# A change to a kernel

A Trainium2 kernel in raw Bass. Each change is traced through the code before it is run; then its result is given, and at the end why.

## The inputs

From the reference program:

~~~python
D_MODEL = 1024
BATCH = 1
SEQ = 512
DEPTH = 1
PLE_DIM = 256
EPS = 1e-6
GLA_HEADS = 4
GLA_DK = D_MODEL // 2 // GLA_HEADS
GLA_DV = D_MODEL // GLA_HEADS
GLA_RANK = 16
GLA_TAU = 16.0
GLA_CHUNK = 64
GLA_QK_W = GLA_HEADS * GLA_DK
GLA_V_W = GLA_HEADS * GLA_DV
ATT_GROUPS = ((128, 1), (512, 4), (2048, 16))
ATT_HEADS_PER_GROUP = 4
ATT_HEAD_DIM = 128
N_ATT_GROUPS = len(ATT_GROUPS)
N_ATT_HEADS = N_ATT_GROUPS * ATT_HEADS_PER_GROUP
ATT_W = ATT_HEADS_PER_GROUP * ATT_HEAD_DIM
ATT_BLOCK = 128
REL_BUCKETS = 32
REL_MAX_DIST = 2048
D_FF = 4 * D_MODEL
NEG_INF = -1e30
SPLIT_SIZES = (GLA_QK_W, GLA_QK_W, GLA_V_W, GLA_V_W, GLA_RANK,
               N_ATT_GROUPS * 3 * ATT_W, 2 * D_MODEL)
IN_COLS = sum(SPLIT_SIZES)
DEPTH_2 = 2
CHUNK = 64
A_HEADS = 4
A_WIDTH = D_MODEL
A_HEAD_DIM = A_WIDTH // A_HEADS
CONV_WIDTH = 4
B_HEADS = 8
B_WIDTH = D_MODEL
B_HEAD_DIM = B_WIDTH // B_HEADS
SB_BLOCK = 128
POOL_WINDOWS = (2, 4, 8, 16)
C_GROUPS = len(POOL_WINDOWS)
def setup_inputs(seed=0):
    out = dict(first_inputs(seed))
    for name, value in second_inputs(seed + 1).items():
        if name != "x":
            out[name + "_2"] = value
    return out
def setup_inputs(seed=0):
    import zlib
    import numpy as np
    out = dict(_drawn_inputs(seed))
    spreads = {}
    factors = {'ln1': 2.82,
     'b_a': 2.754,
     'gla_gn': 5.937,
     'ln3': 200.0,
     'post_norm_g_2': 2.889,
     'bias_i_2': 64.0,
     'head_norm_g_2': 4.201,
     'ln2': 7.067,
     'p': 3.075,
     'w_pp': 3.098,
     'w_pg': 4.45}
    for name, (base, spread) in spreads.items():
        noise = np.random.default_rng([zlib.crc32(name.encode()), seed]).standard_normal(out[name].shape)
        drawn = base * np.exp(spread * noise) if base else spread * noise
        out[name] = __import__('jax').numpy.asarray(drawn.astype(out[name].dtype))
    for name, factor in factors.items():
        out[name] = (out[name] * factor).astype(out[name].dtype)
    return out
~~~

## The kernel

This version passes the check below. Parts that the changes do not touch are left out, as marked.

~~~python
from contextlib import ExitStack
import numpy as np
import concourse.bass as bass
from concourse import mybir
F32 = mybir.dt.float32
F32R = mybir.dt.float32r
U32 = mybir.dt.uint32
ACT = mybir.ActivationFunctionType
ALU = mybir.AluOpType
AX = mybir.AxisListType.X
P = 128
SEQ = 512
MT = SEQ // P
D = 1024
KD = D // P
NCOL = 512
RING = 8
EPS = 1e-6
NEG = -1e30
GLA_HEADS, GLA_DK, GLA_DV, GLA_RANK, GLA_TAU, CHUNK = 4, 128, 256, 16, 16.0, 64
NCH = SEQ // CHUNK
ATT_HEADS, HD = 4, 128
ATT_GROUPS = ((128, 1), (512, 4), (2048, 16))
REL_BUCKETS, REL_MAX_DIST = 32, 2048
D_FF, PLE = 4 * D, 256
LSTM_HEADS, LSTM_HD, CONV = 4, 256, 4
SB_HEADS = 8
POOL_WINDOWS = (2, 4, 8, 16)
POOL_PAD = 16
C_WIDTH = 2 * D
DIAG = (3 * P - 1, 2 * P - 1, 2 * P - 1)
DIAG_AT = (0, DIAG[0], DIAG[0] + DIAG[1])
KEYS = (2 * P, P, P)
# ... lines 34 to 48 left out
def pool_edges():
    t = np.arange(POOL_PAD) + 1
    return np.stack([w / np.minimum(t, w) for w in POOL_WINDOWS]).astype(np.float32)
class Slab:
    def __init__(self, name, sources, banks):
        self.name, self.sources, self.banks = name, sources, banks
        self.n = len(sources)
    def phys(self, c):
        return 1 if self.name == "lstm_f" else c % 4
def plan_slabs(W):
    slabs = []
    def slab(name, w, col, row=0, rows=D, banks=MT):
        slabs.append(Slab(name, [w[row + k * P:row + (k + 1) * P, col:col + NCOL] for k in range(rows // P)], banks))
    def narrow(w, col):
        return [w[b * 512:(b + 1) * 512, col:col + P].rearrange("(k p) c -> p k c", p=P) for b in range(2)]
# ... lines 64 to 88 left out
    def up(g):
        slab("mlp_up", W["w_mlp1"], g * NCOL)
    def down(g):
        for i in range(2):
            slab("mlp_down", W["w_mlp2"], i * NCOL, row=g * NCOL, rows=NCOL)
# ... lines 94 to 119 left out
    for i in range(2):
        slab("even_out1", W["w_out_ab_2"], i * NCOL, row=D)
    for i in range(4):
        slab("odd_z", w_c, C_WIDTH + i * NCOL)
    def pool_in(g):
        slab("pool_in", w_c, g * NCOL)
    def pool_mix(g):
        slab("pool_mix", W["pool_w_2"], 0, row=g * NCOL, rows=NCOL)
# ... lines 128 to 136 left out
    first = bank0 = used0 = 0
    filled = [0] * 4
    for at, s in enumerate(slabs):
        s.at, s.first, s.bank0, s.used0, s.end = at, first, bank0, used0, bank0 + s.banks
        s.need = []
        for c in range(s.banks):
# ... lines 143 to 149 left out
def two_blocks(nc, W, out):
    slabs = plan_slabs(W)
    by_name = {}
# ... lines 153 to 157 left out
    with ctx:
        def sb(name, shape, dt=F32):
            return ctx.enter_context(nc.sbuf_tensor(name, shape, dt))
        def sem(name):
            return ctx.enter_context(nc.semaphore(name))
# ... lines 163 to 171 left out
        ARENA = 22560
# ... lines 173 to 198 left out
        proj = ctx.enter_context(nc.psum_tensor("proj", [P, 4, 512], F32))
        work = ctx.enter_context(nc.psum_tensor("work", [P, 4, 512], F32))
        def view(at, *shape):
            n = int(np.prod(shape))
            assert at + n <= ARENA, (at, shape)
            v = arena[:, at:at + n]
            names = "abc"[:len(shape)]
            if len(shape) == 1:
                return v
            return v.rearrange(f"p ({' '.join(names)}) -> p {' '.join(names)}", **{c: k for c, k in zip(names, shape)})
# ... lines 209 to 252 left out
        post_row = [view(16384, D), view(17408, D)]
        odd_z = view(0, 16, SEQ)
        PADDED = POOL_PAD + SEQ
        pool_raw, pool_sum, pooled = view(8192, 4, PADDED), view(10304, 2, PADDED), view(12800, 4, SEQ)
        diag_dram = [nc.dram_tensor(f"bias_diag{g}", (4, P * DIAG[g]), F32, kind="Internal") for g in range(3)]
        LN1, LN2, LN3, PRE, GN, HN, BA, PS, CONV_AT = 0, 8, 16, 24, 40, 48, 56, 60, 76
        params_loaded, x_loaded = sem("params_loaded"), [sem(f"x_loaded{m}") for m in range(MT)]
        consts_ready = sem("consts_ready")
# ... lines 261 to 304 left out
        def counted(fills):
            at, out_ = 0, {}
            for name, n in fills:
                out_[name] = at
                at += n
            return out_
        ACT_AT = counted([("ln1", 8), ("gla", 8), ("mix", 8), ("ln2", 8), ("ln3", 8), ("pre0", 8), ("yb", 8),
                          ("pre1", 8), ("mixa", 8)])
        AUX_AT = counted([("att", 4), ("mlp", 4 * (D_FF // NCOL)), ("p", 2), ("ya", 8), ("pool", 16), ("mixb", 8)])
        TURN_AT = counted([("ln1", 8), ("gla", 8), ("ln2", 8), ("p", 2), ("ln3", 8), ("pre0", 8), ("ya", 8), ("yb", 8),
                           ("pre1", 8)])
        NORM = {name: n for n, name in enumerate(("ln1", "ln2", "ln3", "pre0", "pre1"))}
        SUMS_AT = counted([("ln1", 1), ("ln2", 1), ("ln3", 1), ("ln_f", 1), ("post0", MT), ("post1", MT)])
        ALL = slice(0, MT)
        def tile(m):
            return slice(m, m + 1)
        SUMS2_AT = {"pre0": 0, "pre1": 1}
        def end(name, which=-1):
            return by_name[name][which].end
        def aux(tile):
            hi, lo = (aux0_hi, aux0_lo) if tile < 4 else (aux1_hi, aux1_lo)
            return hi[:, tile % 4, :], lo[:, tile % 4, :]
        def tile_of(pair):
            return {"act": lambda k: (act_hi[:, k, :], act_lo[:, k, :]), "aux0": aux, "aux1": lambda k: aux(k + 4),
                    "aux": aux}[pair]
        def wait_used(eng, block):
            s, j = blocks[block]
            if j == s.n - 1:
                eng.wait_ge(proj_full, s.end)
            else:
                eng.wait_ge(block_used, s.used0 + j + 1)
        SB_UNITS = SB_HEADS * MT
        SB_STEPS = SB_UNITS + 2
        def spread(group, n):
            todo = [(s, j) for s in group for j in range(s.n)]
            return [todo[len(todo) * i // n:len(todo) * (i + 1) // n] for i in range(n)]
# ... lines 341 to 345 left out
        LOOP_TURNS = 3
        LOOP_SLABS = slabs[first_up.at:first_up.at + 6]
        LOOP_BLOCKS = sum(s.n for s in LOOP_SLABS)
        LOOP_BANKS = sum(s.banks for s in LOOP_SLABS)
        LOOP_USED = sum(s.n - 1 for s in LOOP_SLABS)
        block = ctx.enter_context(nc.Block())
        @block.sync
        def _(sp):
            for m in range(MT):
                sp.dma_start(x[:, m, :], W["x"][0, m * P:(m + 1) * P, :]).then_inc(x_loaded[m], 16)
            loads = [(rows1[LN1:LN1 + 8, :], W["ln1"].rearrange("a (k p) -> (a k) p", p=P)),
                     (rows1[LN2:LN2 + 8, :], W["ln2"].rearrange("a (k p) -> (a k) p", p=P)),
                     (rows1[LN3:LN3 + 8, :], W["ln3"].rearrange("a (k p) -> (a k) p", p=P)),
                     (rows1[PRE:PRE + 16, :], W["pre_norm_g_2"].rearrange("a (k p) -> (a k) p", p=P)),
                     (rows1[GN:GN + 8, :], W["gla_gn"].rearrange("a (k p) -> (a k) p", p=P)),
                     (rows1[HN:HN + 8, :], W["head_norm_g_2"].rearrange("a (k p) -> (a k) p", p=P)),
# ... lines 362 to 372 left out
            def load(b, src):
                if b >= RING:
                    sp.wait_ge(lo_ready, b - RING + 1)
                sp.dma_start(w_raw[:, b % RING, :] if len(src.shape) == 2 else
                             w_raw[:, b % RING, :].rearrange("p (k c) -> p k c", c=P), src)\
                  .then_inc(raw_loaded[b % RING], 16)
# ... lines 379 to 411 left out
            def step(ins):
                steps[0] += 1
                ins.then_inc(pool_step, 1)
                pool.wait_ge(pool_step, steps[0])
# ... lines 416 to 432 left out
            def rest(slot):
                return pool.tensor_tensor(w_lo[:, slot, :], w_raw[:, slot, :], w_hi[:, slot, :].bitcast(F32), ALU.subtract)
# ... lines 435 to 442 left out
        def _(act):
            steps = [0]
            def step(ins):
                steps[0] += 1
                ins.then_inc(act_step, 1)
                act.wait_ge(act_step, steps[0])
            def w_hi_of(b):
                act.wait_ge(raw_loaded[b % RING], 16 * (b // RING + 1))
                if b >= RING:
                    wait_used(act, b - RING)
                act.copy(w_hi[:, b % RING, :], w_raw[:, b % RING, :]).then_inc(hi_ready, 1)
            prepared = [0]
            def prepare(end_):
                while prepared[0] < end_:
                    w_hi_of(prepared[0])
                    prepared[0] += 1
            def ahead(s):
                until = s
                while until.at + 1 < len(slabs) and (until is s or until.n == 0):
                    until = slabs[until.at + 1]
                prepare(s.first + s.n)
                prepare(min(until.first + until.n, s.first + s.n + RING - 2))
            def bank(s, c):
                act.wait_ge(proj_full, s.bank0 + c + 1)
                return proj[:, s.phys(c), :]
            def fill_hi(pair, base, n, turn=None, gain=None, src=None, ready=None, after=0, k0=0):
                if after:
                    act.wait_ge(proj_full, after)
                sem_, tile = (act_hi_ready, tile_of(pair)) if pair == "act" else (aux_hi_ready, tile_of(pair))
                for k in range(k0, n):
                    hi, _ = tile(k)
                    if turn is not None:
                        act.wait_ge(turned, turn + k + 1)
                        if gain is None:
                            act.copy(hi, work[:, k % 4, :]).then_inc(sem_, 1)
                        else:
                            act.activation(hi, work[:, k % 4, :], ACT.Copy, scale=cols[:, gain + k:gain + k + 1])\
                               .then_inc(sem_, 1)
                    else:
                        act.wait_ge(ready[0], ready[1](k))
                        act.copy(hi, src[:, k, :]).then_inc(sem_, 1)
            def head_roots(src):
                act.preload_act_table_set("sqrt_and_others")
                width = D // 4
                for r in range(16):
                    sq_ = squares[:, r // 2, (r % 2) * width:(r % 2 + 1) * width]
                    ins = act.activation(sq_, src(r), ACT.Square, accum_out=stat[:, r:r + 1])
                step(ins)
                act.activation(root[:], stat[:], ACT.Sqrt, bias=eps_col[:, 0:1], scale=1.0 / width)\
                   .then_inc(head_root_ready, 1)
            def sum_squares(src, m, half, what=0, scratch=None):
                col = (what * 2 + half) * MT + m
                return act.activation(squares[:, col if scratch is None else scratch, :], src[:, m, half * NCOL:(half + 1) * NCOL], ACT.Square,
                                      accum_out=stat[:, col:col + 1])
            def half_squared(src, half, ready):
                for m in range(MT):
                    act.wait_ge(ready[0], ready[1] + m + 1)
                    ins = sum_squares(src, m, half)
                return ins
            def token_root(name, which=ALL):
                act.wait_ge(sums_added, SUMS_AT[name] + which.start + 1)
                act.activation(root[:, which], stat[:, which], ACT.Sqrt, bias=eps_col[:, 0:1], scale=1.0 / D)\
                   .then_inc(root_ready, 1)
            def second_root(src, m=0, n=1):
                act.activation(root[:, MT + m:MT + m + n], src, ACT.Sqrt, bias=eps_col[:, 0:1], scale=1.0 / D)\
                   .then_inc(root2_ready, 1)
            def rest_squared(name, src, s, then=None):
                for m in range(MT):
                    act.wait_ge(proj_free, s.bank0 + m + 1)
                    sum_squares(src, m, 1).then_inc(sums_ready, 1)
                    token_root(name, tile(m))
                    if m >= MT - 2:
                        prepare(min(s.first + s.n + (2 if m < MT - 1 else 5), n_blocks))
                    if then:
                        then(m)
            def sqrt_table():
                act.preload_act_table_set("sqrt_and_others")
# ... lines 520 to 527 left out
            a_slab = by_name["gla_a"][0]
            prepare(a_slab.first + a_slab.n)
            act.wait_ge(cols_ready, 1)
            fill_hi("act", ACT_AT["ln1"], KD, turn=TURN_AT["ln1"], gain=LN1)
            ahead(a_slab)
            act.preload_act_table_set("natural_log_exp_and_others")
            act.wait_ge(gate_full, GLA_HEADS)
            prepare(by_name["gla_q"][0].first + KD)
            for h in range(GLA_HEADS):
                ins = act.activation(gate_l1[:, h, :], work[:, h, :], ACT.Abs, bias=cols[:, BA + h:BA + h + 1])
# ... lines 538 to 567 left out
            def output_copied(m):
                for b in range(2):
                    act.wait_ge(gla_o_full, 2 * m + b + 1)
                    act.copy(gla_o[:, m, b * 512:(b + 1) * 512], work[:, b, :]).then_inc(gla_o_copied, 1)
            for m in range(MT):
                for s, j in gla_beside[min(2 * m + 2, NCH - 1)]:
                    prepare(s.first + j + 1)
                if m == MT - 1:
                    ahead(by_name["gla_r"][1])
# ... lines 577 to 605 left out
            def values(g):
                s = by_name[f"att_v{g}"][0]
                ahead(s)
                for m in range(MT):
                    act.copy(att_v[g][:, m, :], bank(s, m)).then_inc(proj_free, 1)
# ... lines 611 to 622 left out
            for i, s in enumerate(by_name["mix_gate"]):
                ahead(s)
                for c in range(4):
                    act.activation(mix[:, 4 * i + c, :], bank(s, c), ACT.Sigmoid).then_inc(proj_free, 1)
            fill_hi("aux0", AUX_AT["att"], 4, src=att_o, ready=(att_o_copied, lambda k: k + 1))
            fill_hi("act", ACT_AT["gla"], KD, turn=TURN_AT["gla"], gain=GN, after=end("mix_gate"))
            for s in [by_name["att_out"][0]] + by_name["gla_out"]:
                ahead(s)
            fill_hi("act", ACT_AT["mix"], 4, src=mix, ready=(mix_ready, lambda k: k + 1), after=end("gla_out"))
            ahead(by_name["att_out"][1])
            fill_hi("act", ACT_AT["mix"], KD, src=mix, ready=(mix_ready, lambda k: k + 1), k0=4)
            mixes = by_name["mix_out"]
            ahead(mixes[0])
# ... lines 636 to 641 left out
            act.dma_start(ln_f_row, bass.AP(W["ln_f"].tensor, 0, [[0, P], [1, D]])).then_inc(ple_loaded, 16)
            fill_hi("act", ACT_AT["ln2"], KD, turn=TURN_AT["ln2"], gain=LN2, after=end("mix_out"))
            def mlp_turned(full, n, par, n0):
                for c in range(4):
                    act.wait_ge(proj_full, full + (c + 1))
                    if n0 + c >= 2:
                        act.wait_ge(squared, n + (c - 1))
                        act.wait_ge(aux_hi_ready, AUX_AT["mlp"] + n + (c - 1))
                    act.activation(relu[:, c % 2, :], proj[:, c, :], ACT.Relu).then_inc(proj_free, 1)
                    act.wait_ge(proj_free, full + (c + 1))
                    act.activation(aux(4 * par + c)[0], relu[:, c % 2, :], ACT.Square).then_inc(aux_hi_ready, 1)
# ... lines 653 to 656 left out
            s0 = LOOP_SLABS[0]
            prepare(s0.first)
            with act.Fori(0, LOOP_TURNS) as i:
                b = s0.first
                def loop_hi(n):
                    nonlocal b
                    for _ in range(n):
                        act.wait_ge(raw_loaded[b % RING], i * (16 * LOOP_BLOCKS // RING) + 16 * (b // RING + 1))
                        r = b - RING
                        if r < s0.first:
                            rs, rj = blocks[r + LOOP_BLOCKS]
                            full, used = rs.end - LOOP_BANKS, rs.used0 - LOOP_USED
                        else:
                            rs, rj = blocks[r]
                            full, used = rs.end, rs.used0
                        if rj == rs.n - 1:
                            act.wait_ge(proj_full, i * LOOP_BANKS + full)
# ... lines 674 to 683 left out
            prepared[0] += LOOP_TURNS * LOOP_BLOCKS
            prepare(downs[-2].first + RING - 2)
            fill_hi("aux0", AUX_AT["p"], 2, turn=TURN_AT["p"])
            ahead(downs[-2])
            sqrt_table()
# ... lines 689 to 692 left out
            for i, s in enumerate(by_name["ple_p"]):
                ahead(s)
                for m in range(MT):
                    act.copy(ple_pp[:, m, i * NCOL:(i + 1) * NCOL], bank(s, m)).then_inc(proj_free, 1)
            fill_hi("act", ACT_AT["ln3"], KD, turn=TURN_AT["ln3"], gain=LN3, after=end("mlp_up"))
            def embedding_gate(s, m, n):
                if n >= 2:
                    act.wait_ge(ple_done, n - 1)
                act.activation(ple_sig[:, n % 2, :], bank(s, m), ACT.Sigmoid).then_inc(proj_free, 1)
            def both_squared(m, half):
                act.wait_ge(ple_done, half * MT + m + 1)
                sum_squares(x, m, half)
                act.wait_ge(x_gain_ready, half * MT + m + 1)
                return sum_squares(ple_pp, m, half, what=1)
# ... lines 707 to 709 left out
            for m in range(MT):
                embedding_gate(first, m, m)
            prepare(second.first + second.n)
            for m in range(MT):
                both_squared(m, 0)
            for m in range(MT):
                if m == MT - 1:
                    prepare(second.first + second.n + 5)
                embedding_gate(second, m, MT + m)
                if m == MT - 1:
# ... lines 720 to 724 left out
            second_root(scale[:], 0, MT)
            fill_hi("act", ACT_AT["pre0"], KD, turn=TURN_AT["pre0"], gain=PRE, after=end("ple_gate"))
            ahead(by_name["lstm_i"][0])
            ahead(by_name["lstm_f"][0])
# ... lines 729 to 739 left out
            def convolved(n):
                for c in range(4):
                    act.wait_ge(conv_done, 4 * n + c + 1)
                    t = (lstm_q, lstm_k)[n // 2][:, 4 * (n % 2) + c, :]
                    act.activation(t, t, ACT.Silu).then_inc(conv_silu, 1)
# ... lines 745 to 752 left out
            for s, j in heads_beside[0] + heads_beside[1]:
                prepare(s.first + j + 1)
            convolved(3)
            v4 = lstm_v.rearrange("p m (h c) -> p m h c", h=LSTM_HEADS)
            for h in range(LSTM_HEADS):
                if h + 1 < LSTM_HEADS:
                    for s, j in heads_beside[h + 2]:
                        prepare(s.first + j + 1)
                else:
                    ahead(by_name["lstm_v"][1])
# ... lines 763 to 780 left out
                    act.activation(gate_tmp[:, n % 2, :], bank(s, m), ACT.Sigmoid).then_inc(proj_free, 1)
                    n += 1
            act.wait_ge(lstm_gated, 2 * MT)
            head_roots(lambda r: lstm_h[:, r // LSTM_HEADS, (r % LSTM_HEADS) * LSTM_HD:(r % LSTM_HEADS + 1) * LSTM_HD])
            n = 0
            act.preload_act_table_set("silu_and_others")
            for s in by_name["lstm_z"]:
                ahead(s)
                for m in range(MT):
                    if n >= 2:
                        act.wait_ge(ya_ready, n - 1)
                    act.activation(gate_tmp[:, n % 2, :], bank(s, m), ACT.Silu).then_inc(proj_free, 1)
                    n += 1
            ahead(by_name["sb_q"][0])
            fill_hi("aux", AUX_AT["ya"], KD, turn=TURN_AT["ya"], gain=HN)
            ahead(by_name["sb_k"][0])
            ahead(by_name["sb_v"][0])
            def log_terms(u):
                nk = (u % MT + 1) * P
                l_ = sb_l[:, u % 2, 0:nk]
                act.wait_ge(sb_z_full, u + 1)
                if u >= 2:
                    act.wait_ge(sb_at_full, u - 1)
                act.activation(l_, work[:, u % 2, 0:nk], ACT.Abs).then_inc(sb_abs, 1)
                act.wait_ge(sb_abs, u + 1)
                step(act.activation(l_, l_, ACT.Exp, scale=-1.0))
                act.activation(l_, l_, ACT.Ln, bias=1.0).then_inc(sb_l1, 1)
            def weights(u):
                act.wait_ge(sb_t, u + 1)
                l_ = sb_l[:, u % 2, 0:(u % MT + 1) * P]
                act.activation(l_, l_, ACT.Exp).then_inc(sb_a, 1)
            def weights_copied(u):
                nk = (u % MT + 1) * P
                act.wait_ge(sb_at_full, u + 1)
                if u >= 2:
                    act.wait_ge(sb_o_full, u - 1)
                act.copy(sb_at[:, u % 2, 0:nk], work[:, 2, 0:nk]).then_inc(sb_at_ready, 1)
            def values_copied(half):
                s = by_name["sb_v"][half]
                for m in range(MT):
                    act.copy(sb_v[half][:, m, :], bank(s, m)).then_inc(proj_free, 1)
            def gates(i):
                s = by_name["sb_z"][i]
                act.wait_ge(sb_o_full, SB_UNITS // 2)
                for m in range(MT):
                    if i:
                        act.wait_ge(yb_ready, m + 1)
                    act.activation(sb_gate[:, m, :], bank(s, m), ACT.Silu).then_inc(proj_free, 1)
                act.preload_act_table_set("natural_log_exp_and_others")
            values_copied(0)
            act.preload_act_table_set("natural_log_exp_and_others")
            for i in range(SB_STEPS + 1):
                if 2 <= i < SB_STEPS:
                    weights_copied(i - 2)
                if 1 <= i <= SB_UNITS:
                    weights(i - 1)
                if i < SB_UNITS:
                    log_terms(i)
                for s, j in [x_ for later in beside[i:i + 3] for x_ in later]:
                    prepare(s.first + j + 1)
                for s, j in beside[i]:
                    if j == s.n - 1 and s is by_name["sb_v"][1]:
                        values_copied(1)
                    elif j == s.n - 1 and s.name == "sb_z":
                        gates(by_name["sb_z"].index(s))
            ahead(by_name["even_out0"][1])
            act.wait_ge(yb_ready, 2 * MT)
            for r in range(2):
                act.dma_start(post_row[r], bass.AP(W["post_norm_g_2"].tensor, r * D, [[0, P], [1, D]]))\
                   .then_inc(post_loaded, 16)
            fill_hi("act", ACT_AT["yb"], KD, turn=TURN_AT["yb"], after=end("sb_z"))
            def layer_squared(name, slabs_, then=None):
                ahead(slabs_[0])
                sqrt_table()
                prepare(slabs_[1].first + slabs_[1].n)
                half_squared(y, 0, (proj_free, slabs_[0].bank0))
                rest_squared(name, y, slabs_[1], then)
            def next_squared(m):
                act.wait_ge(x_half, m + 1)
                sum_squares(x, m, 0, 1, scratch=m)
                act.wait_ge(x_final, MT + m + 1)
                sum_squares(x, m, 1, 1, scratch=MT + m).then_inc(sums2_ready, 1)
                act.wait_ge(sums2_added, m + 1)
                second_root(stat[:, 2 * MT + m:2 * MT + m + 1], m)
            layer_squared("post0", by_name["even_out1"], next_squared)
            fill_hi("act", ACT_AT["pre1"], KD, turn=TURN_AT["pre1"], gain=PRE + 8, after=end("even_out1"))
            act.preload_act_table_set("silu_and_others")
            for i, s in enumerate(by_name["odd_z"]):
                ahead(s)
                for c in range(4):
                    act.activation(odd_z[:, 4 * i + c, :], bank(s, c), ACT.Silu).then_inc(proj_free, 1)
            def pool_hi_of(n):
                act.wait_ge(pool_done, n + 1)
                act.copy(aux(n % 8)[0], pooled[:, n % 4, :]).then_inc(aux_hi_ready, 1)
            for g, s in enumerate(by_name["pool_in"]):
                ahead(s)
                for c in range(4):
                    if g:
                        act.wait_ge(pool_done, 4 * (g - 1) + c + 1)
                    act.copy(pool_raw[:, c, POOL_PAD:PADDED], bank(s, c)).then_inc(proj_free, 1)
                if g + 1 == len(POOL_WINDOWS):
                    fill_hi("act", ACT_AT["mixa"], KD, src=odd_z, after=end("pool_in"),
                            ready=(proj_free, lambda k: by_name["pool_mix"][k // 4].bank0 + k % 4 + 1))
                if g:
                    ahead(by_name["pool_mix"][g - 1])
                for c in range(4):
                    pool_hi_of(4 * g + c)
                    if c == 1 and g + 1 < len(POOL_WINDOWS):
                        prepare(by_name["pool_in"][g + 1].first + KD)
            ahead(by_name["odd_out0"][0])
            ahead(by_name["pool_mix"][3])
            fill_hi("aux", AUX_AT["mixb"], KD, src=odd_z[:, KD:2 * KD, :], after=end("pool_mix"),
                    ready=(proj_free, lambda k: by_name["pool_mix"][2 + k // 4].bank0 + k % 4 + 1))
            ahead(by_name["odd_out0"][1])
            layer_squared("post1", by_name["odd_out1"])
        @block.vector
        def _(vec):
            steps = [0]
            def step(ins):
                steps[0] += 1
                ins.then_inc(vec_step, 1)
                vec.wait_ge(vec_step, steps[0])
            def bank(s, c):
                vec.wait_ge(proj_full, s.bank0 + c + 1)
                return proj[:, s.phys(c), :]
            def fill_lo(pair, base, n, turn=False, gain=None, src=None, k0=0):
                hi_sem, sem_ = (act_hi_ready, act_ready) if pair == "act" else (aux_hi_ready, aux_ready)
                for k in range(k0, n):
                    hi, lo = tile_of(pair)(k)
                    vec.wait_ge(hi_sem, base + k + 1)
                    v = work[:, k % 4, :] if turn else src[:, k, :]
                    if gain is None:
                        vec.tensor_tensor(lo, v, hi.bitcast(F32), ALU.subtract).then_inc(sem_, 1)
                    else:
                        vec.scalar_tensor_tensor(lo, v, cols[:, gain + k:gain + k + 1], hi.bitcast(F32),
                                                 ALU.mult, ALU.subtract).then_inc(sem_, 1)
            def head_scales(n):
                vec.wait_ge(head_root_ready, n)
                step(vec.reciprocal(rstd[:], root[:]))
            def token_scale(name, which=ALL):
                at = SUMS_AT[name] + which.start + 1
                vec.wait_ge(sums_ready, at)
                vec.tensor_tensor(stat[:, which], stat[:, which], stat[:, MT + which.start:MT + which.stop], ALU.add)\
                   .then_inc(sums_added, 1)
                vec.wait_ge(root_ready, at)
                step(vec.reciprocal(rstd[:, which], root[:, which]))
            def second_scale(name, which=ALL):
                vec.wait_ge(root2_ready, SUMS2_AT[name] + which.start + 1)
                second = slice(MT + which.start, MT + which.stop)
                step(vec.reciprocal(rstd[:, second], root[:, second]))
            def diagonal(by, m):
                vec.tensor_scalar(root_diag[:, m, :], ident[:], by, None, ALU.mult).then_inc(scaled, 1)
            def scaled_tokens(name):
                token_scale(name)
                for m in range(MT):
                    diagonal(rstd[:, m:m + 1], m)
            def add_to_x(s, i, norm=None):
                for m in range(MT):
                    xm = x[:, m, i * NCOL:(i + 1) * NCOL]
                    vec.tensor_tensor(xm, xm, bank(s, m), ALU.add).then_inc(proj_free, 1)
                if norm:
                    scaled_tokens(norm)
            scaled_tokens("ln1")
            vec.wait_ge(params_loaded, 16 * 15)
            vec.memset(rel_rows[REL_BUCKETS:REL_BUCKETS + 1, :], NEG).then_inc(rel_ready, 1)
            vec.wait_ge(cols_full, 1)
            vec.tensor_copy(cols[:, 0:CONV_AT], work[:, 0, 0:CONV_AT])
            vec.tensor_copy(cols[:, CONV_AT:CONV_AT + 64], work[:, 0, P:P + 64]).then_inc(cols_ready, 1)
            vec.wait_ge(cols_ready, 1)
            fill_lo("act", ACT_AT["ln1"], KD, turn=True, gain=LN1)
            step(vec.memset(reset, 1.0))
            step(vec.memset(reset.rearrange("p (c t) -> p c t", t=CHUNK)[:, :, 0:1], 0.0))
# ... lines 953 to 1027 left out
                    def biased_logits(dst, src, b):
                        return vec.scalar_tensor_tensor(dst, src, HD ** -0.5, b, ALU.mult, ALU.add)
# ... lines 1030 to 1080 left out
            fill_lo("aux0", AUX_AT["att"], 4, src=att_o)
            fill_lo("act", ACT_AT["gla"], KD, turn=True, gain=GN)
            def through_gate(s, first):
                for c in range(4):
                    t = mix[:, first + c, :]
                    vec.tensor_tensor(t, t, bank(s, c), ALU.mult).then_inc(proj_free, 1)
            def mixed(s, first):
                for c in range(4):
                    t, u = mix[:, first + c, :], mix[:, KD + first + c, :]
                    vec.wait_ge(proj_free, s.bank0 + c + 1)
                    vec.tensor_tensor(t, t, u, ALU.add).then_inc(mix_ready, 1)
# ... lines 1092 to 1095 left out
            through_gate(gla1, 4)
            fill_lo("act", ACT_AT["mix"], 4, src=mix)
            through_gate(att1, KD + 4)
            mixed(att1, 4)
            fill_lo("act", ACT_AT["mix"], KD, src=mix, k0=4)
            for i, s in enumerate(by_name["mix_out"]):
                add_to_x(s, i, "ln2" if i else None)
            fill_lo("act", ACT_AT["ln2"], KD, turn=True, gain=LN2)
            ups, downs = by_name["mlp_up"], by_name["mlp_down"]
            def mlp_rest(full, n, par, n0):
                for c in range(4):
                    vec.wait_ge(proj_free, full + (c + 1))
                    if n0 + c >= 2:
                        vec.wait_ge(aux_ready, AUX_AT["mlp"] + n + (c - 1))
                    vec.tensor_tensor(relu_sq[:, c % 2, :], relu[:, c % 2, :], relu[:, c % 2, :], ALU.mult).then_inc(squared, 1)
                    vec.wait_ge(squared, n + (c + 1))
                    vec.wait_ge(aux_hi_ready, AUX_AT["mlp"] + n + (c + 1))
                    hi, lo = aux(4 * par + c)
                    vec.tensor_tensor(lo, relu_sq[:, c % 2, :], hi.bitcast(F32), ALU.subtract).then_inc(aux_ready, 1)
            def mlp_add(full, i):
                for m in range(MT):
                    xm = x[:, m, i * NCOL:(i + 1) * NCOL]
                    vec.wait_ge(proj_full, full + (m + 1))
                    vec.tensor_tensor(xm, xm, proj[:, m, :], ALU.add).then_inc(proj_free, 1)
# ... lines 1120 to 1131 left out
            add_to_x(downs[-1], 1, "ln3")
            fill_lo("act", ACT_AT["ln3"], KD, turn=True, gain=LN3)
            n = 0
            for i, s in enumerate(by_name["ple_gate"]):
# ... lines 1136 to 1154 left out
            for m in range(MT):
                vec.tensor_scalar(x[:, m, :], ple_pp[:, m, :], rstd[:, m:m + 1], None, ALU.mult).then_inc(x_final, 1)
            fill_lo("act", ACT_AT["pre0"], KD, turn=True, gain=PRE)
            H = LSTM_HEADS
            vec.tensor_scalar(row["i"], bank(by_name["lstm_i"][0], 0)[0:H, :], lstm_b[:, 0:1], None, ALU.add).then_inc(proj_free, 1)
# ... lines 1160 to 1175 left out
            def chunks(r):
                return row[r].rearrange("p (m t) -> p m t", m=MT)
# ... lines 1178 to 1270 left out
            def queries(half):
                s = by_name["sb_q"][half]
                for h in range(4):
                    vec.tensor_scalar(sb_q[half][:, h, :], bank(s, h), HD ** -0.5, None, ALU.mult).then_inc(proj_free, 1)
            def keys(half):
                s = by_name["sb_k"][half]
                for h in range(4):
                    vec.tensor_copy(sb_k[half][:, h, :], bank(s, h)).then_inc(proj_free, 1)
            def terms(u):
                nk = (u % MT + 1) * P
                z, l_ = work[:, u % 2, 0:nk], sb_l[:, u % 2, 0:nk]
                own = slice(nk - P, nk)
                vec.wait_ge(sb_l1, u + 1)
                step(vec.scalar_tensor_tensor(l_, z, 0.0, l_, ALU.max, ALU.add))
                step(vec.tensor_tensor(l_[:, own], l_[:, own], before_ok[:], ALU.mult))
                ones = one_col[:, 0:1].to_broadcast([P, nk])
                step(vec.tensor_tensor_scan(l_[:, ::-1], ones, l_[:, ::-1], 0.0, ALU.mult, ALU.add))
                step(vec.tensor_tensor(l_, z, l_, ALU.subtract))
                vec.tensor_tensor(l_[:, own], l_[:, own], before_neg[:], ALU.add).then_inc(sb_t, 1)
            def output(u):
                h, blk = u // MT, u % MT
                vec.wait_ge(sb_o_full, u + 1)
                vec.tensor_copy(sb_o[:, blk, h * HD:(h + 1) * HD], work[:, 3, 0:HD]).then_inc(sb_o_copied, 1)
            def gated(i):
                vec.wait_ge(sb_o_copied, SB_UNITS // 2 * (i + 1))
                for m in range(MT):
                    vec.wait_ge(proj_free, by_name["sb_z"][i].bank0 + m + 1)
                    o_ = sb_o[:, m, i * NCOL:(i + 1) * NCOL]
                    vec.tensor_tensor(o_, o_, sb_gate[:, m, :], ALU.mult).then_inc(yb_ready, 1)
            def first_half_out(name, i):
                s = by_name[name][i]
                for m in range(MT):
                    vec.tensor_copy(y[:, m, i * NCOL:(i + 1) * NCOL], bank(s, m)).then_inc(proj_free, 1)
            queries(0)
            fill_lo("aux", AUX_AT["ya"], KD, turn=True, gain=HN)
            keys(0)
            for i in range(SB_STEPS + 1):
# ... lines 1308 to 1324 left out
            def layer_out(name, first, second):
                if name == "post0":
                    fill_lo("act", ACT_AT["yb"], KD, turn=True)
                else:
                    first_half_out("odd_out0", 0)
                    pool_mixed(3)
                    fill_lo("aux", AUX_AT["mixb"], KD, src=odd_z[:, KD:2 * KD, :])
                    first_half_out("odd_out0", 1)
                vec.wait_ge(proj_free, end(first))
                vec.wait_ge(post_loaded, 32)
                for i, s in enumerate(by_name[second]):
                    part = slice(i * NCOL, (i + 1) * NCOL)
                    for m in range(MT):
# ... lines 1338 to 1349 left out
                        if name == "post0":
                            vec.wait_ge(sums2_ready, m + 1)
                            c = 2 * MT + m
                            vec.tensor_tensor(stat[:, c:c + 1], stat[:, c:c + 1], stat[:, c + MT:c + MT + 1], ALU.add)\
                               .then_inc(sums2_added, 1)
                            second_scale("pre1", tile(m))
                            diagonal(rstd[:, MT + m:MT + m + 1], m)
            layer_out("post0", "even_out0", "even_out1")
            fill_lo("act", ACT_AT["pre1"], KD, turn=True, gain=PRE + 8)
            step(vec.memset(pool_raw[:, :, 0:POOL_PAD], 0.0))
            step(vec.memset(pool_sum[:, :, 0:POOL_PAD], 0.0))
            n = 0
            def pool_lo_of(n):
                vec.wait_ge(aux_hi_ready, AUX_AT["pool"] + n + 1)
                hi, lo = aux(n % 8)
                vec.tensor_tensor(lo, pooled[:, n % 4, :], hi.bitcast(F32), ALU.subtract).then_inc(aux_ready, 1)
            def pool_mixed(g):
                s = by_name["pool_mix"][g]
                for c in range(4):
                    t = odd_z[:, 4 * g + c, :]
                    vec.scalar_tensor_tensor(t, bank(s, c), cols[:, PS + 4 * g + c:PS + 4 * g + c + 1], t,
                                             ALU.mult, ALU.mult).then_inc(proj_free, 1)
            for g, s in enumerate(by_name["pool_in"]):
                w = POOL_WINDOWS[g]
                if g == 3:
                    fill_lo("act", ACT_AT["mixa"], KD, src=odd_z)
                for c in range(4):
                    if g and c == (1 if g == 3 else 2):
# ... lines 1378 to 1396 left out
        def _(pe):
            def three(out_, a_hi, a_lo, b_hi, b_lo, first, last):
                pe.matmul(out_, a_hi, b_hi, start=first, stop=False)
                pe.matmul(out_, a_hi, b_lo, start=False, stop=False)
                return pe.matmul(out_, a_lo, b_hi, start=False, stop=last)
            def natural(m):
                return slice(m * P, (m + 1) * P)
            def by_stride(z):
                return slice(z, SEQ, 4)
            def slab_block(s, j, kind, pair, k, tokens, wait_bank):
# ... lines 1407 to 1418 left out
                ins if j == s.n - 1 else ins.then_inc(block_used, 1)
            def slab(s, kind, pair="act", ready=None, tokens=natural, k0=0, before=None):
                for j in range(s.n):
                    if before:
                        before(j)
                    pe.wait_ge(lo_ready, s.first + j + 1)
                    if ready:
                        pe.wait_ge(ready[0], ready[1] + k0 + j + 1)
                    def wait_bank(c):
                        if s.need[c]:
                            pe.wait_ge(proj_free, s.need[c])
                    slab_block(s, j, kind, pair, k0 + j, tokens, wait_bank)
            def slab_by_bank(s, pair, ready=None):
                for c in range(s.banks):
# ... lines 1433 to 1476 left out
            def turn_tile(src, k, ready_sem, base, by_root=False, tiles=range(MT)):
                if k >= 4:
                    pe.wait_ge(ready_sem, base + k - 3)
                for m in tiles:
                    o_, i_ = work[:, k % 4, m * P:(m + 1) * P], src[:, m, k * P:(k + 1) * P]
                    ins = pe.matmul(o_, i_, root_diag[:, m, :], start=True, stop=True) if by_root else \
                        pe.transpose(o_, i_, ident[:])
                if MT - 1 in tiles:
                    ins.then_inc(turned, 1)
            def ahead_of(tile):
                def before(k):
                    for t in range(0 if k == 0 else k + 2, min(k + 3, KD)):
                        tile(t)
                return before
            def turn(src, ready_sem, base):
                return ahead_of(lambda k: turn_tile(src, k, ready_sem, base))
            def turn_norm(name, src=x):
                pe.wait_ge(scaled, MT * (NORM[name] + 1))
                return ahead_of(lambda k: turn_tile(src, k, act_ready, ACT_AT[name], by_root=True))
            def turn_norm_by_tile(name, src=x):
                pe.wait_ge(scaled, MT * NORM[name] + MT - 1)
                for k in range(4):
                    turn_tile(src, k, act_ready, ACT_AT[name], by_root=True, tiles=range(MT - 1))
                pe.wait_ge(scaled, MT * (NORM[name] + 1))
                return ahead_of(lambda k: turn_tile(src, k, act_ready, ACT_AT[name], by_root=True,
                                                    tiles=range(0 if k >= 4 else MT - 1, MT)))
            def ready_act(name):
                return act_ready, ACT_AT[name]
            pe.wait_ge(consts_ready, 1)
            pe.wait_ge(params_loaded, 16 * 15)
# ... lines 1507 to 1529 left out
            for h in range(GLA_HEADS):
# ... lines 1531 to 1534 left out
                ins.then_inc(gla_att_full, 1)
            pe.wait_ge(proj_free, end("gla_v"))
            pe.wait_ge(gla_att_ready, GLA_HEADS)
            for m in range(MT):
# ... lines 1539 to 1568 left out
            for g in range(3):
# ... lines 1570 to 1574 left out
                for h in range(ATT_HEADS):
# ... lines 1576 to 1578 left out
                    for z in range(4):
                        q_ = att_q[:, h, natural(z)]
                        if g == 0:
                            k0 = max(z - 1, 0) * P
                            n_ = P if z == 0 else 2 * P
                            o_ = work[:, 2 * (h % 2) + z // 2, (z % 2) * 2 * P:(z % 2) * 2 * P + n_]
                            ins = pe.matmul(o_, q_, att_k[:, h, k0:k0 + n_], start=True, stop=True)
                        else:
                            ins = pe.matmul(work[:, h, natural(z)], q_, att_k[:, h, natural(z)], start=True, stop=True)
# ... lines 1588 to 1606 left out
            def probs_turned(u):
                h, g = u // 3, u % 3
                pe.wait_ge(p_scaled, u + 1)
                if g == 0:
                    if h:
                        pe.wait_ge(pt_copied[2], h)
                    for at, (z, kb) in enumerate(pairs):
                        k0 = z * KEYS[0] + (0 if kb < z else P)
                        ins = pe.transpose(work[:, at // 4, (at % 4) * P:(at % 4 + 1) * P], att_p[0][:, h, k0:k0 + P], ident[:])
                else:
                    if g == 2:
# ... lines 1618 to 1623 left out
            def values_weighted(u):
                h, g = u // 3, u % 3
                if g == 0 and h:
                    pe.wait_ge(att_o_copied, h)
                pe.wait_ge(pt_copied[g], 2 * h + 2 if g == 0 else h + 1)
                todo = [(at, kb, natural(z)) for at, (z, kb) in enumerate(pairs)] if g == 0 else \
                       [(z, z, by_stride(z)) for z in range(4)]
                for n, (at, kb, t) in enumerate(todo):
                    ins = pe.matmul(work[:, 3, t], att_v[g][:, kb, h * HD:(h + 1) * HD], att_pt[g][:, at * P:(at + 1) * P],
                                    start=(g == 0 and n == 0), stop=(g == 2 and n == 3), skip_group_check=True)
                ins.then_inc(pv_done, 1)
            pe.wait_ge(proj_free, end("att_v2"))
            probs_turned(0)
            for u in range(12):
# ... lines 1638 to 1646 left out
            def two_tiles(k):
                for t in (2 * k, 2 * k + 1):
                    turn_tile(gla_o, t, act_ready, ACT_AT["gla"])
            slab(by_name["att_out"][0], "features", pair="aux0", ready=(aux_ready, AUX_AT["att"]), before=two_tiles)
            slabs_of("gla_out", "features", ready=ready_act("gla"))
# ... lines 1652 to 1656 left out
            def down_pair(g):
                for i in range(2):
                    slab(downs[2 * g + i], "tokens", pair=f"aux{g % 2}", ready=(aux_ready, AUX_AT["mlp"] + 4 * g))
# ... lines 1660 to 1682 left out
            H = LSTM_HEADS
            slabs_of("lstm_q", "features")
            pe.wait_ge(lstm_exps, 4)
            pe.wait_ge(act_ready, ACT_AT["pre0"] + KD)
            for at, r in enumerate(("a", "wa", "emt")):
                for m in range(MT):
# ... lines 1689 to 1694 left out
            def blocks_beside(todo, kind):
                for s, j in todo:
                    pe.wait_ge(lo_ready, s.first + j + 1)
                    slab_block(s, j, kind, "act", j, natural, lambda c: pe.wait_ge(proj_free, s.need[c]))
# ... lines 1699 to 1726 left out
            va = lstm_v.rearrange("p m (h c) -> p m h c", h=H)
            pe.wait_ge(proj_free, end("lstm_v"))
            pe.wait_ge(s_ready, H)
            pe.wait_ge(lstm_kt_ready, 2 * H)
# ... lines 1731 to 1760 left out
            def scores(u):
                half, h, nk = u // 16, u % 16 // MT, (u % MT + 1) * P
                if u % 16 == 0:
                    pe.wait_ge(proj_free, by_name["sb_k"][half].end)
                if u >= 2:
                    pe.wait_ge(sb_t, u - 1)
                pe.matmul(work[:, u % 2, 0:nk], sb_q[half][:, h, natural(u % MT)], sb_k[half][:, h, 0:nk],
                          start=True, stop=True).then_inc(sb_z_full, 1)
            def weights_turned(u):
                pe.wait_ge(sb_a, u + 1)
                if u:
                    pe.wait_ge(sb_at_ready, u)
                for kb in range(u % MT + 1):
                    ins = pe.transpose(work[:, 2, natural(kb)], sb_l[:, u % 2, natural(kb)], ident[:])
                ins.then_inc(sb_at_full, 1)
            def values(u):
                half, h, n_ = u // 16, u % 16 // MT, u % MT + 1
                if u % 16 == 0:
                    pe.wait_ge(proj_free, by_name["sb_v"][half].end)
                pe.wait_ge(sb_at_ready, u + 1)
                if u:
                    pe.wait_ge(sb_o_copied, u)
                for kb in range(n_):
                    ins = pe.matmul(work[:, 3, 0:HD], sb_at[:, u % 2, natural(kb)], sb_v[half][:, kb, h * HD:(h + 1) * HD],
                                    start=(kb == 0), stop=(kb == n_ - 1))
                ins.then_inc(sb_o_full, 1)
# ... lines 1787 to 1798 left out
            pe.wait_ge(yb_ready, 2 * MT)
            slab(by_name["even_out1"][0], "tokens", ready=ready_act("yb"), before=turn(sb_o, act_ready, ACT_AT["yb"]))
            slab_by_bank(by_name["even_out1"][1], "act")
            slab(by_name["odd_z"][0], "features", ready=ready_act("pre1"), before=turn_norm_by_tile("pre1"))
            slabs_of("odd_z", "features", skip=1)
            ins_, mixes = by_name["pool_in"], by_name["pool_mix"]
            def mix_group(g):
                slab(mixes[g], "features", pair=f"aux{g % 2}", ready=(aux_ready, AUX_AT["pool"] + 4 * g))
# ... lines 1807 to 1815 left out
_INS = ["x", "p", "ln1", "w_in", "w_a2", "b_a", "gla_gn", "w_o_gla", "w_o_attn", "w_out", "ln2", "w_mlp1", "w_mlp2",
        "ln3", "w_pp", "w_pg", "rel_bias", "ln_f", "pre_norm_g_2", "post_norm_g_2", "w_in_ab_2", "conv_qk_2",
        "bias_i_2", "bias_f_2", "head_norm_g_2", "w_out_ab_2", "w_in_c_2", "pool_w_2", "pool_scale_2", "w_out_c_2"]
_FLAT = {"w_in": (D, -1), "w_a2": (GLA_RANK, -1), "w_o_gla": (D, D), "w_o_attn": (-1, D), "w_out": (D, D),
# ... lines 1820 to 1822 left out
def kernel(**inputs):
# ... lines 1824 to 1827 left out
    def give(name, a):
        arrays[f"in_{name}"] = a
        aps[name] = nc.dram_tensor(f"in_{name}", a.shape, mybir.dt.from_np(a.dtype), kind="ExternalInput").ap()
# ... lines 1831 to 1835 left out
    out = nc.dram_tensor("out", (1, SEQ, D), F32, kind="ExternalOutput").ap()
# ... lines 1837 to 1840 left out
~~~

## The check

Each version is built for the chip and then run in the instruction-level simulator with its race detector on. The run must end, and the outputs must be finite and agree with the reference within bounds. A version can fail by a data race, a semaphore race, a deadlock, NaN or inf, wrong values, a read of memory that it has not written, or a refusal by the build. The simulator fills memory that was never written with NaN and refuses most reads of bytes that still belong to an earlier tile. The race detector takes semaphore waits and drains, with what follows from them, as order. Queue order serves between TensorE's matmuls and transposes, except in the row-tile case below; on another engine it does not order a compute instruction's write after an earlier compute instruction's read, whatever the distance. It also counts as data races, when nothing orders them, two engines on one PSUM bank and 32-partition quadrant, reads included; two matmuls from different row tiles of one tiling mode into one bank and quadrant; and two Pool instructions in which different Q7 cores both read or both write the same 16 partitions, the cores being counted from each operand's start partition. A wait on an engine's compute instruction covers its earlier compute instructions. Most reads of SBUF or PSUM bytes last written under another tensor's name are refused, padding included.

## Change 1, to the kernel above

~~~diff
--- before.py
+++ after.py
@@ -863,7 +863,9 @@
                 act.wait_ge(sums2_added, m + 1)
                 second_root(stat[:, 2 * MT + m:2 * MT + m + 1], m)
             layer_squared("post0", by_name["even_out1"], next_squared)
-            fill_hi("act", ACT_AT["pre1"], KD, turn=TURN_AT["pre1"], gain=PRE + 8, after=end("even_out1"))
+            fill_hi("act", ACT_AT["pre1"], 4, turn=TURN_AT["pre1"], gain=PRE + 8, after=end("even_out1"))
+            ahead(by_name["odd_z"][0])
+            fill_hi("act", ACT_AT["pre1"], KD, turn=TURN_AT["pre1"], gain=PRE + 8, k0=4)
             act.preload_act_table_set("silu_and_others")
             for i, s in enumerate(by_name["odd_z"]):
                 ahead(s)
~~~

### Trace

1. The single hunk is on the ACT queue, after `layer_squared("post0", ...)`.
 - The `pre1` fill of 8 tiles is cut to tiles 0..3. It keeps `after=end("even_out1")`, and touches `act_hi`, `work` banks 0..3, `turned` and `act_hi_ready`.
 - A new `ahead(by_name["odd_z"][0])` touches `w_hi` slots, `raw_loaded`, `block_used` and `hi_ready`.
 - A second `fill_hi(..., KD, ..., k0=4)` writes tiles 4..7, without `after`.

2. First half of the fill. For k = 0..3 ACT waits `turned` >= TURN_AT["pre1"]+k+1, reads `work[:, k, :]`, writes `act_hi` tile k and raises `act_hi_ready` to ACT_AT["pre1"]+4. The `after` wait comes before tile 0, so the old act tiles are free of the `even_out1` matmuls. Later tiles on this in-order queue sit behind the same wait. Dropping `after` from the second call therefore loses nothing. Counts are unchanged too: `for k in range(k0, n)` gives 4 + 4 = 8 increments, and `turn + k + 1` uses the absolute k.

3. What the new `ahead` asks for. Let F = `odd_z[0].first`. The `odd_z` slabs are built in a row by `slab("odd_z", w_c, C_WIDTH + i * NCOL)` with rows=D, so each has n = 8 blocks. They follow `even_out1[1]` directly. Inside `ahead`, `until` moves from `odd_z[0]` to `odd_z[1]`, whose n is 8, and stops. The calls are then `prepare(F + 8)` and `prepare(min(F + 16, F + 8 + 6))`, that is `prepare(F + 14)`.

4. Where `prepared` stands on entry. `rest_squared` on `even_out1[1]` at m = 3 ran `prepare(min(s.first + s.n + 5, n_blocks))`, which is F+5. So the new call handles b = F+5 .. F+13.

5. Waits in `w_hi_of(b)`: `raw_loaded` for b, then `wait_used(act, b - RING)`.
 - b = F+5..F+7 need blocks F-3..F-1, all of `even_out1[1]`. The last of them is covered by `proj_full` >= its end, already awaited by `after`. How `slab_by_bank` counts the others is left out, but the passing code waits for the same values before `odd_z[0]` finishes, and they belong to a finished slab.
 - b = F+8..F+11 need `block_used` >= used0+1 .. used0+4, for blocks 0..3 of `odd_z[0]`.
 - b = F+12 needs `block_used` >= used0+5, for block 4.
 - b = F+13 needs used0+6, for block 5.

6. Can PE supply blocks 0..3 with only four act tiles filled? PE runs `slab(by_name["odd_z"][0], "features", ready=ready_act("pre1"), before=turn_norm_by_tile("pre1"))`. Block j waits `act_ready` >= ACT_AT["pre1"]+j+1. VectorE's `fill_lo("act", ACT_AT["pre1"], KD, turn=True, gain=PRE + 8)` raises `act_ready` to base+4 from the four hi tiles. Before block 2 the turning of tile 4 waits base+1; tile 5 before block 3 waits base+2. Both are met. Blocks 0..3 run, if their banks are free, and `block_used` reaches used0+4. ACT passes b = F+11.

7. Can PE supply block 4? `before(4)` turns tile 6 on `act_ready` >= base+3, met. Then `pe.wait_ge(ready[0], ready[1] + k0 + j + 1)` asks `act_ready` >= base+5. VectorE's k = 4 trip waits `hi_sem` >= base+5. That increment comes only from ACT's `act.copy`/`act.activation` for tile 4, in the second `fill_hi`, queued behind the `ahead`. ACT is at `wait_used` for F+4, asking `block_used` >= used0+5. Since j = 4 is not s.n-1 = 7, the `block_used` branch is taken.

8. Could something else break the ring? The only printed increment of `block_used` is the one closing `slab_block`, on PE, whose queue stands at block 4. The body of `slab_block` is partly left out, but the blocking wait is in `slab` itself, before that call. SP and Pool cannot help: raw F+12 loads on `lo_ready` >= F+5, and neither fills act tiles. The cycle is ACT (block 4 used) -> PE (`act_ready` base+5) -> VectorE (`act_hi_ready` base+5) -> ACT.

9. Is the old order free of it? There all 8 hi tiles precede the first `ahead(odd_z[0])`, so PE can consume blocks 4 and 5 while ACT waits. The similar split around `ahead(by_name["att_out"][1])` differs: the held-back mix tiles feed `mix_out`, not the slab whose blocks the prefetch waits on.

10. Other hazards: `work` banks stay guarded by `turned` and `act_ready`, and the later `ahead(odd_z[0])` in the loop would be a no-op. No race or illegal operand appears. The cyclic wait is independent of timing, so the forecast is that the run stops with ACT, PE and VectorE waiting on each other.

Verdict before the run: it deadlocks (chance of passing: 2 in 100).

### Result

The version deadlocked.

~~~text
DeadlockException: Deadlock detected!
simulate(): machine quiescent with 48 timeline(s) still parked — deadlock:
  core 0 I-1240: parked on SemWait { wait: SyncWait { sync_type: semaphore, id: 115, ant_name: Some("lo_ready"), wait_mode: sem_ge_imm, wait_value: Some(535), wait_reg: None }, receive_overhead_ns: 0 }
  core 0 I-14299: parked on SemWait { wait: SyncWait { sync_type: semaphore, id: 120, ant_name: Some("act_ready"), wait_mode: sem_ge_imm, wait_value: Some(61), wait_reg: None }, receive_overhead_ns: 29 }
~~~

## Trying a fix

Step 7 found it: `act_ready` 61 is 56 + 5, PE's wait for act tile 4 at `odd_z[0]` block 4. The `lo_ready` 535 wait is likely SP's, stalled behind it. The early prefetch must stop at F+11, whose slots need only blocks 0..3.

~~~diff
--- before.py
+++ after.py
@@ -865,5 +865,5 @@
             layer_squared("post0", by_name["even_out1"], next_squared)
             fill_hi("act", ACT_AT["pre1"], 4, turn=TURN_AT["pre1"], gain=PRE + 8, after=end("even_out1"))
-            ahead(by_name["odd_z"][0])
+            prepare(by_name["odd_z"][0].first + KD + 4)
             fill_hi("act", ACT_AT["pre1"], KD, turn=TURN_AT["pre1"], gain=PRE + 8, k0=4)
             act.preload_act_table_set("silu_and_others")
~~~

`prepare` now ends with b = F+11, which waits for block 3. Blocks 0..3 need only act tiles 0..3, and the failed run shows PE got past them to `act_ready` 61. ACT then fills tiles 4..7, and the loop's own `ahead` takes F+12 and F+13 afterwards. Counts stay equal. The remaining risk is a second fault in the left-out Pool or `slab_block` lines, which looks small. Chance of passing: 95 in 100.

The patched version passed the check.

The pass confirms that ending early preparation at F+11 removes the deadlock; the patched version was not run on a chip. The patch cures the fault. "need only blocks 0..3" is too narrow: F+5..F+7 need the last blocks of `even_out1[1]`. It gives up preparing F+12 and F+13 early, and tile 4 still waits for block 3. Splitting the fill after six tiles would likely allow the full `ahead`, untried.

## Why change 1 failed

An in-order queue must not wait for a consumer's step that itself needs work queued behind that wait; the rule follows from the code's waits. Before the change, all eight tiles were filled ahead of the first `ahead` on this slab, which kept these lines safe. The Trainium skill describes ScalarE's queue as strict FIFO and lists unsatisfiable semaphore waits as a cause of hangs, so a chip would hang too (not run).

The trace in hindsight. The forecast was right, by the right cause. The printed messages hold no `block_used` wait, so ACT's place at F+12 is read from the code and borne out by the patch. Steps 5 and 7 decided it. Step 5 leaned on `slab_by_bank`, left out, for b = F+5 and F+6, and step 8 on the partly hidden `slab_block`. PE's wait at block 4 settles that blocks 0..3 were passed, which step 6 had made conditional on free banks; the pass of the patched version, which waits for block 3, agrees. Step 9's comparison also holds: the prefetch of `att_out[1]` waits for no block later than those of `att_out[1]` itself.

To carry over. When a prefetch into a ring is moved ahead of part of an operand fill on the same queue, find the newest block whose use the prefetch waits for, and check that its consumer needs no tile still unfilled behind the prefetch.
